# A change to a kernel

A Trainium2 kernel in raw Bass. Each change is traced through the code before it is run; then its result is given, and at the end why.

## The inputs

From the reference program:

~~~python
D_MODEL = 1024
BATCH = 1
SEQ = 512
DEPTH = 1
CHUNK = 64
N_META = 16
LEAD_PAD = 112
QBLOCK = 128
MIX_WIDTH = D_MODEL
RET_HEADS = 4
RET_DIM = MIX_WIDTH // 2 // RET_HEADS
DSA_HEADS = 8
DSA_OUT_DIM = MIX_WIDTH // 2 // DSA_HEADS
DSA_KV_DIM = 128
DSA_QK_DIM = DSA_KV_DIM
IDX_HEADS = 8
IDX_DIM = 64
DSA_TOPK_MAX = 256
ROPE_THETA = 10000.0
PEER_HEADS = 8
PEER_NKEYS = 128
PEER_N_EXPERTS = PEER_NKEYS * PEER_NKEYS
PEER_KEY_DIM = 256
PEER_TOPK = 16
PEER_BLOCK = 128
EPS = 1e-6
NEG = -1e30
SPLIT_SIZES = (RET_HEADS * RET_DIM,) * 4 + (DSA_HEADS * DSA_QK_DIM, DSA_KV_DIM, DSA_KV_DIM,
                                            IDX_HEADS * IDX_DIM, IDX_DIM, IDX_HEADS)
IN_WIDTH = sum(SPLIT_SIZES)
kernel_name = "hybrid_retention_dsa_peer_meta"
_drawn_inputs = setup_inputs
def setup_inputs(seed: int = 0) -> dict:
    key = jax.random.key(seed)
    ks = jax.random.split(key, 12)
    f32 = jnp.float32
    x = jax.random.normal(ks[0], (BATCH, SEQ, D_MODEL), f32)
    meta_tokens = jax.random.normal(ks[1], (N_META, D_MODEL), f32)
    norm_mix = 1.0 + 0.02 * jax.random.normal(ks[2], (DEPTH, D_MODEL), f32)
    w_in = jax.random.normal(ks[3], (DEPTH, D_MODEL, IN_WIDTH), f32) * D_MODEL ** -0.5
    w_uv = jax.random.normal(ks[4], (DEPTH, DSA_HEADS, DSA_KV_DIM, DSA_OUT_DIM), f32) * DSA_KV_DIM ** -0.5
    w_out = jax.random.normal(ks[5], (DEPTH, MIX_WIDTH, D_MODEL), f32) * MIX_WIDTH ** -0.5
    norm_ffn = 1.0 + 0.02 * jax.random.normal(ks[6], (DEPTH, D_MODEL), f32)
    peer_wq = jax.random.normal(ks[7], (DEPTH, D_MODEL, PEER_HEADS, PEER_KEY_DIM), f32) * D_MODEL ** -0.5
    peer_subkeys = jax.random.normal(ks[8], (DEPTH, PEER_HEADS, 2, PEER_NKEYS, PEER_KEY_DIM // 2), f32) * (PEER_KEY_DIM // 2) ** -0.5
    peer_u = jax.random.normal(ks[9], (DEPTH, PEER_N_EXPERTS, D_MODEL), f32) * D_MODEL ** -0.5
    peer_v = jax.random.normal(ks[10], (DEPTH, PEER_N_EXPERTS, D_MODEL), f32) * PEER_HEADS ** -0.5
    norm_final = 1.0 + 0.02 * jax.random.normal(ks[11], (D_MODEL,), f32)
    return {"x": x, "meta_tokens": meta_tokens, "norm_mix": norm_mix, "w_in": w_in,
            "w_uv": w_uv, "w_out": w_out, "norm_ffn": norm_ffn, "peer_wq": peer_wq,
            "peer_subkeys": peer_subkeys, "peer_u": peer_u, "peer_v": peer_v,
            "norm_final": norm_final}
def setup_inputs(seed=0):
    import zlib
    import numpy as np
    out = dict(_drawn_inputs(seed))
    spreads = {}
    factors = {}
    for name, (base, spread) in spreads.items():
        noise = np.random.default_rng([zlib.crc32(name.encode()), seed]).standard_normal(out[name].shape)
        drawn = base * np.exp(spread * noise) if base else spread * noise
        out[name] = __import__('jax').numpy.asarray(drawn.astype(out[name].dtype))
    for name, factor in factors.items():
        out[name] = (out[name] * factor).astype(out[name].dtype)
    return out
~~~

## The kernel

This version passes the check below. Parts that the changes do not touch are left out, as marked.

~~~python
from contextlib import ExitStack
import numpy as np
import concourse.bass as bass
from concourse import mybir
P = 128
D = 1024
KT = D // P
META = 16
FRAMES = 512
NB = FRAMES // P
ROWS = META + FRAMES
CHUNK = 64
# ... lines 13 to 16 left out
PEER_HEADS, NKEYS, PEER_TOPK = 8, 128, 16
# ... lines 18 to 39 left out
    ("rq", [(RQ, 512)], False),
    ("rg", [(RG, 512)], False),
]
MISC_W = 256 + IDX_DIM + IDX_HEADS
FIRST_SPLIT = 4
ROUND_COST = 150
# ... lines 46 to 52 stand in the diff
ZERO_COLS = 1536
ZERO_STORES = P * DENSE // ZERO_COLS
def tables():
    f = np.float32
    pos = np.concatenate([np.arange(META, ROWS), np.arange(META)]).astype(f)
    out = {}
# ... lines 59 to 78 left out
    out["ident"] = np.eye(P, dtype=f)
    out["iota"] = np.tile(np.arange(P, dtype=f), (P, 1))
    return out
def program(nc, io):
    with ExitStack() as ctx:
        in_phase, lasting = [], []
        def sem(name):
            in_phase.append(nc.alloc_semaphore(name))
            return in_phase[-1]
# ... lines 88 to 90 left out
        def free_semaphores():
            nc.clear_and_free_semaphores(list(in_phase))
            in_phase.clear()
            nc.all_engine_barrier()
        def sb(name, shape, dt=F32, c=None, side=None):
            return (c or ctx).enter_context(nc.sbuf_tensor(name, shape, dt, side=side))
        def sb_high(name, shape, dt=F32, c=None):
            return sb(name, shape, dt, c, "right")
        ident = sb("ident", [P, P])
# ... lines 100 to 106 stand in the diff
            mixed = sb("mixed", [P, NB, D], c=rows_ctx)
            ss_final = sb("ss_final", [P, NB], c=rows_ctx)
            with ExitStack() as c:
                st = dict(
                    rq_t=sb("rq_t", [P, RET_HEADS, FRAMES], c=c),
                    rk_t=sb("rk_t", [P, RET_HEADS, ROWS], c=c),
# ... lines 113 to 119 left out
                with ExitStack() as c2:
                    hi = sb("h_hi", [P, KT, ROWS], F32R, c=c2)
                    lo = sb("h_lo", [P, KT, ROWS], F32R, c=c2)
                    ws = WeightStream(c2, "in", lasting_sem, sb)
                    with ExitStack() as c3:
                        normed_inputs(c3, hi, lo, mixed, st, ws, **base)
                    with ExitStack() as c3:
                        project(c3, hi, lo, st, mixed, ws, **base)
                with ExitStack() as c2:
                    mixing(c2, st, mixed, **base)
            free_semaphores()
            h2 = mixed
            with ExitStack() as c:
                high = ExitStack()
                x_hi = sb_high("x_hi", [P, KT, FRAMES], F32R, c=high)
                x_lo = sb_high("x_lo", [P, KT, FRAMES], F32R, c=high)
# ... lines 136 to 141 stand in the diff
                    wq = TileStream(c3, "wq", lasting_sem, sb, psum, (0, 1))
                    ss = sb("ss_ffn", [P, NB], c=c3)
                    with ExitStack() as c4:
                        output_projection(c4, mixed, h2, x_hi, x_lo, ss, wq, ut, **base)
# ... lines 146 to 158 stand in the diff
def normed_inputs(c, hi, lo, mixed, st, ws, **base):
    spare = st["gate"][0:META].rearrange("p b n -> p (b n)")
    norm_rows(c, mixed, (spare[:, 0:D], spare[:, D:2 * D]), base["io"]["norm_mix"], hi, lo, None, "mix", ws=ws,
              **base)
def norm_rows(c, xs, meta, g_dram, hi, lo, sums, name, nc, io, sem, sb, psum, ident, iota, ws=None, **_):
    off = META if meta else 0
# ... lines 165 to 168 left out
    ss = sums if sums is not None else sb("ss_" + name, [P, nblk], c=c)
# ... lines 170 to 186 left out
    with nc.Block() as block:
        @block.sync
        def _(sp):
            if meta:
                sp.dma_start(ident[:], io["ident"]).then_inc(ident_in, 16)
                for b in range(NB):
                    sp.dma_start(xs[:, b], io["x"][b * P:(b + 1) * P, :]).then_inc(rows_in[b], 16)
                sp.dma_start(xm, io["meta_tokens"]).then_inc(rows_in[NB], 16)
            sp.dma_start(gcol[:], g_dram).then_inc(g_in, 16)
            if ws:
                for u in range(KT):
                    load_unit(sp, ws, u, in_unit(io, u))
            if meta:
                sp.dma_start(iota[:], io["iota"]).then_inc(iota_in, 16)
# ... lines 201 to 207 left out
        def _(dve):
            if meta:
                nc.vector.memset(ss[:], 1.0).then_inc(ss_init, 1)
                dve.wait_ge(squared, nblk)
            nc.vector.tensor_scalar(ss[:], ss[:], 1.0 / D, EPS, ALU.mult, ALU.add).then_inc(mean_done, 1)
            dve.wait_ge(root, 1)
            newton_rstd(nc, dve, sb, sem, c, name, rstd[:], ss[:], rstd_done)
            for b in range(NB):
                nc.vector.tensor_scalar(xn[:, b], xs[:, b], rstd[:, b:b + 1], None, ALU.mult).then_inc(scaled, 1)
            if meta:
                nc.vector.tensor_scalar(xmn, xm, rstd[0:META, NB:NB + 1], None, ALU.mult).then_inc(scaled, 1)
            dve.wait_ge(g_in, 16)
            for k in range(KT):
                dve.wait_ge(hi_done, k + 1)
                nc.vector.scalar_tensor_tensor(
                    out=lo[:, k, off:off + FRAMES], in0=psum[:, k % 4, :], scalar=gcol[:, k:k + 1],
                    in1=hi[:, k, off:off + FRAMES].bitcast(F32), op0=ALU.mult, op1=ALU.subtract).then_inc(lo_done, 1)
            if meta:
                dve.wait_ge(turned, KT + 1)
                nc.vector.tensor_tensor(mt[:], psum[:, 4, 0:KT * META].rearrange("p (k m) -> p k m", m=META),
                                        gcol[:].unsqueeze(2).broadcast_to([P, KT, META]), ALU.mult).then_inc(mt_done, 1)
# ... lines 229 to 231 left out
                nc.vector.tensor_tensor(lo[:, :, 0:META], mt[:], hi[:, :, 0:META].bitcast(F32),
                                        ALU.subtract).then_inc(mt_done, 1)
        @block.scalar
        def _(act):
            if meta:
# ... lines 237 to 239 left out
                for b in range(NB):
                    act.wait_ge(rows_in[b], 16)
                    nc.scalar.activation(xn[:, b], xs[:, b], ACT.Square, accum_out=ss[:, b:b + 1]).then_inc(squared, 1)
                act.wait_ge(rows_in[NB], 16)
                nc.scalar.activation(xmn, xm, ACT.Square, accum_out=ss[0:META, NB:NB + 1]).then_inc(squared, 1)
            act.wait_ge(mean_done, 1)
            nc.scalar.activation(rstd[:], ss[:], ACT.Sqrt).then_inc(root, 1)
# ... lines 247 to 278 left out
    def __init__(self, c, name, sem, sb, ring=WRING):
        self.ring = ring
# ... lines 281 to 295 left out
def split_hi(nc, act, ws, u, loads, w):
# ... lines 297 to 299 left out
    nc.scalar.activation(ws.hi[:, u % ws.ring, 0:w], ws.raw[:, u % RAWRING, 0:w], ACT.Copy).then_inc(ws.hi_done, 1)
def split_lo(eng_ops, eng, ws, u, w):
    eng.wait_ge(ws.hi_done, u + 1)
    eng_ops.tensor_tensor(ws.lo[:, u % ws.ring, 0:w], ws.raw[:, u % RAWRING, 0:w],
                            ws.hi[:, u % ws.ring, 0:w].bitcast(F32), ALU.subtract).then_inc(ws.lo_done, 1)
# ... lines 305 to 322 left out
def project(c, hi, lo, st, mixed, ws, nc, io, sem, sb, psum, ident, **_):
# ... lines 324 to 347 left out
    for ci, (name, _, meta) in enumerate(CHUNKS):
# ... lines 349 to 356 left out
    order = list(range(NB))[::-1]
# ... lines 358 to 390 left out
    with nc.Block() as block:
        @block.sync
        def _(sp):
            sp.dma_start(rope128[:], io["rope128"]).then_inc(tables_in, 16)
            sp.dma_start(rope64[:], io["rope64"]).then_inc(tables_in, 16)
# ... lines 396 to 474 left out
        def dve_add(dve, j):
# ... lines 476 to 481 left out
            if h == 0:
                nc.vector.tensor_scalar(r, relu[:, j % 4, 0:w], iw[:, b, 0:1], None, ALU.mult).then_inc(idx_added, 1)
            else:
                dve.wait_ge(idx_added, j - pieces(b)[0] + 1)
                nc.vector.scalar_tensor_tensor(out=r, in0=relu[:, j % 4, 0:w], scalar=iw[:, b, h:h + 1],
                                               in1=r, op0=ALU.mult, op1=ALU.add).then_inc(idx_added, 1)
        def dve_round(dve, q, t):
# ... lines 489 to 501 left out
            if t == ROUNDS - 1:
                nc.vector.tensor_scalar(r, r, TAKEN, NEG, ALU.not_equal, ALU.mult).then_inc(bias_done, 1)
# ... lines 504 to 519 left out
        def _(pool):
            u = FIRST_SPLIT
            for i, (ci, name, b) in enumerate(outs):
# ... lines 523 to 533 left out
                if name == "misc":
                    nc.gpsimd.tensor_tensor(rot[0:r, n % 2, 0:192], t_cos[0:r, n % 2, 0:192], t_sin[0:r, n % 2, 0:192], ALU.add)
                    nc.gpsimd.tensor_tensor(rot[0:r, n % 2, 192:256], t_cos[0:r, n % 2, 128:192],
                                            t_sin[0:r, n % 2, 128:192], ALU.add).then_inc(rot_done, 1)
                else:
                    nc.gpsimd.tensor_tensor(rot[0:r, n % 2, :], t_cos[0:r, n % 2, :], t_sin[0:r, n % 2, :],
                                            ALU.add).then_inc(rot_done, 1)
        @block.scalar
        def _(act):
            def copy_turned(i):
# ... lines 544 to 549 left out
                if name == "misc":
                    nc.scalar.activation(st["dk_t"][:, col:col + r], bank[:, 0:r], ACT.Copy)
                    nc.scalar.activation(ik_t[:, col:col + r], bank[:, P:P + r], ACT.Copy).then_inc(turned_copied, 1)
# ... lines 553 to 559 left out
                nc.scalar.activation(dst, v, ACT.Copy).then_inc(turned_copied, 1)
            def copy_plain(i):
# ... lines 562 to 564 left out
                slot = 0 if b == NB else b + 1
                if name == "rg":
                    nc.scalar.activation(st["gate"][:, b], bank, ACT.Silu).then_inc(copied, 1)
                elif name == "rv":
                    nc.scalar.activation(st["rv"][0:r, slot], bank[0:r], ACT.Copy).then_inc(copied, 1)
                else:
# ... lines 571 to 574 left out
                    nc.scalar.activation(st["dv"][0:r, slot], bank[0:r, P:2 * P], ACT.Copy).then_inc(copied, 1)
# ... lines 576 to 598 left out
def newton_rstd(nc, dve, sb, sem, c, name, rstd, var, done):
# ... lines 600 to 604 left out
    nc.vector.tensor_tensor(step[:], rstd, rstd, ALU.mult).then_inc(stepped, 1)
    dve.wait_ge(stepped, 2)
    nc.vector.tensor_tensor(step[:], step[:], var, ALU.mult).then_inc(stepped, 1)
    dve.wait_ge(stepped, 3)
    nc.vector.tensor_scalar(step[:], step[:], -0.5, 1.5, ALU.mult, ALU.add).then_inc(stepped, 1)
    dve.wait_ge(stepped, 4)
    nc.vector.tensor_tensor(rstd, rstd, step[:], ALU.mult).then_inc(done, 1)
    dve.wait_ge(done, 1)
def mixing(c, st, mixed, nc, io, sem, sb, psum, ident, **_):
# ... lines 614 to 637 left out
    HEADS = NB * DSA_HEADS
# ... lines 639 to 642 left out
    total = sb("att_total", [P, HEADS], c=c)
# ... lines 644 to 667 left out
    with nc.Block() as block:
        @block.sync
        def _(sp):
            sp.dma_start(decay_m[:], io["decay_meta"]).then_inc(meta_in, 16)
            for h in range(RET_HEADS):
                sp.dma_start(decay[:, h], io["decay"][:, h]).then_inc(tables_in[h], 16)
            sp.dma_start(w_uv[:], io["w_uv"]).then_inc(uv_in, 16)
# ... lines 675 to 747 left out
        def _(dve):
            def decays(h):
                dve.wait_ge(tables_in[h], 16)
                for j in range(NB + 1):
# ... lines 752 to 757 left out
                    nc.vector.tensor_tensor(ret_scores[0:m, h % 2, j, 0:w], psum[0:m, 4 + i % 4, 0:w],
                                            table[0:m, h, 0:w], ALU.mult).then_inc(decayed, 1)
# ... lines 760 to 766 left out
            def normalize(h):
                cols = slice(h * P, (h + 1) * P)
                for b in range(NB):
                    nc.vector.tensor_scalar(mixed[:, b, cols], sums[:, h, b * P:(b + 1) * P], moments[:, h, b, 0:1],
                                            rstd[:, h, b:b + 1], ALU.subtract, ALU.mult).then_inc(normed, 1)
# ... lines 772 to 774 left out
            def mask(i):
# ... lines 776 to 780 left out
                nc.vector.tensor_tensor_reduce(out=split(masked[:, i % 3, 0:w], b), in0=in_bank(2 * (i % 2), b),
                                               in1=split(st["bias"][:, b, 0:w], b), scale=1.0, scalar=TAKEN,
                                               op0=ALU.add, op1=ALU.max, accum_out=peak[:, i:i + 1]).then_inc(mask_done, 1)
                dve.wait_ge(mask_done, i + 1)
                nc.vector.tensor_scalar(shift[:, i:i + 1], peak[:, i:i + 1], -scale, None, ALU.mult).then_inc(shift_done, 1)
# ... lines 786 to 793 left out
            def finish(b):
                hs = slice(b * DSA_HEADS, (b + 1) * DSA_HEADS)
                dve.wait_ge(exp_done, (b + 1) * DSA_HEADS)
                nc.vector.reciprocal(inv[:, hs], total[:, hs]).then_inc(inv_done, 1)
                dve.wait_ge(inv_done, b + 1)
                dve.wait_ge(upped, (b + 1) * DSA_HEADS)
                nc.vector.tensor_tensor(mixed[:, b, MIX:D].rearrange("p (h d) -> p h d", d=DSA_OUT),
                                        psum[:, 7, :].rearrange("p (h d) -> p h d", d=DSA_OUT),
                                        inv[:, hs].unsqueeze(2).broadcast_to([P, DSA_HEADS, DSA_OUT]),
                                        ALU.mult).then_inc(att_done, 1)
# ... lines 804 to 811 left out
            nc.vector.tensor_scalar(var[:], moments[:, :, :, 1], EPS, None, ALU.add).then_inc(var_done, 1)
# ... lines 813 to 825 left out
        def _(act):
            for h in range(RET_HEADS):
                act.wait_ge(summed, h + 1)
                nc.scalar.activation(sums[:, h], psum[:, h, :], ACT.Copy).then_inc(sums_copied, 1)
            act.wait_ge(var_done, 1)
            nc.scalar.activation(rstd[:], var[:], ACT.Sqrt).then_inc(root, 1)
            for i in range(HEADS + 4):
                b = i // DSA_HEADS
                if i < HEADS:
# ... lines 835 to 838 left out
                    nc.scalar.activation(probs[:, i % 3, 0:w], masked[:, i % 3, 0:w], ACT.Exp, bias=shift[:, i:i + 1],
                                         scale=scale, accum_out=total[:, i:i + 1]).then_inc(exp_done, 1)
                if 3 <= i < HEADS + 3:
# ... lines 842 to 844 left out
                    nc.scalar.activation(out_t[:, (i - 3) % 2], psum[:, 6, 0:P], ACT.Copy).then_inc(out_copied, 1)
def output_projection(c, mixed, h2, m_hi, m_lo, ss, wq, ut, nc, io, sem, sb, psum, ident, **_):
# ... lines 847 to 857 left out
    with nc.Block() as block:
        @block.sync
        def _(sp):
            for u, (half, k) in enumerate(units):
                load_unit(sp, ws, u, [io["w_out"][k * P:(k + 1) * P, half * 512:half * 512 + 512]])
                if u == 3:
                    for b in range(NB):
                        sp.dma_start(x[:, b], io["x"][b * P:(b + 1) * P, :]).then_inc(x_in, 16)
# ... lines 866 to 897 left out
        def _(act):
            for k in range(KT):
                act.wait_ge(turned, k + 1)
                nc.scalar.activation(m_hi[:, k], psum[:, k % 4, :], ACT.Copy).then_inc(hi_done, 1)
# ... lines 902 to 909 left out
            for b in range(NB):
                act.wait_ge(added, NB + b + 1)
                nc.scalar.activation(x[:, b], h2[:, b], ACT.Square, accum_out=ss[:, b:b + 1]).then_inc(squared, 1)
        @block.vector
        def _(dve):
            for k in range(KT):
                dve.wait_ge(hi_done, k + 1)
                nc.vector.tensor_tensor(m_lo[:, k], psum[:, k % 4, :], m_hi[:, k].bitcast(F32), ALU.subtract).then_inc(lo_done, 1)
# ... lines 918 to 920 left out
            ut.split_lo(nc.vector, dve, 0, 0)
            dve.wait_ge(x_in, 16 * NB)
            for n in range(2 * NB):
                half, b = divmod(n, NB)
# ... lines 925 to 927 left out
                nc.vector.tensor_tensor(h2[:, b, cols], psum[:, bank, :], x[:, b, cols], ALU.add).then_inc(added, 1)
class TileStream:
    def __init__(self, c, name, sem, sb, psum, banks):
# ... lines 931 to 938 left out
        self.bank_read = sem("ts_bank_read_" + name)
    def load(self, sp, tiles, n, slot, e, first):
        if not first:
            sp.wait_ge(self.lo_done, n - 1)
        sp.dma_start(self.raw[:, slot], tiles[bass.ds(e, 1)].rearrange("o p k m -> p (o k) m")) \
            .then_inc(self.loaded[slot], 16)
    def split_hi(self, nc, act, n, slot, use, first):
        act.wait_ge(self.loaded[slot], use * 16)
        if not first:
            act.wait_ge(self.product_done, n - 1)
        nc.scalar.activation(self.hi[:, slot], self.raw[:, slot], ACT.Copy).then_inc(self.hi_done, 1)
    def split_lo(self, eng_ops, eng, n, slot):
        eng.wait_ge(self.hi_done, n + 1)
        eng_ops.tensor_tensor(self.lo[:, slot], self.raw[:, slot], self.hi[:, slot].bitcast(F32),
                              ALU.subtract).then_inc(self.lo_done, 1)
    def product(self, nc, pe, x_hi, x_lo, n, slot, first):
        pe.wait_ge(self.lo_done, n + 1)
        if not first:
            pe.wait_ge(self.bank_read, n - 1)
        for k in range(KT):
            last = three_pass(nc, self.bank[slot], self.hi[:, slot, k], self.lo[:, slot, k], x_hi[:, k], x_lo[:, k],
                              k == 0, k == KT - 1)
        last.then_inc(self.product_done, 1)
class UpTiles(TileStream):
    def __init__(self, c, name, sem, sb, psum, banks):
        super().__init__(c, name, sem, sb, psum, banks)
        self.out = sb("ut_out_" + name, [P, 2, FRAMES], c=c)
        self.stored = [sem(f"ut_stored_{name}{i}") for i in range(2)]
        self.sparse_stored = [sem(f"ut_sparse_stored_{name}{i}") for i in range(2)]
# ... lines 968 to 982 stand in the diff
    STEPS = NG * NB
    K = PEER_TOPK
    sub_keys = sb("sub_keys", [P, SETS, NKEYS], c=c)
    q_t = sb("q_t", [P, 2 * G, FRAMES], c=c)
    s = sb("key_scores", [P, 2, G, NKEYS], c=c)
    work = sb("key_work", [P, G, NKEYS], c=c)
# ... lines 989 to 992 left out
    best = sb("best", [P, NB, PEER_HEADS, K], c=c)
    place = sb("place", [P, NB, PEER_HEADS, K], U32, c=c)
    place_half = sb("place_half", [P, 2, PEER_HEADS, K], U32, c=c)
    place_f = sb("place_f", [P, 2, PEER_HEADS, K], c=c)
    idx_f = sb("idx_f", [P, 2, PEER_HEADS, 2, K], c=c)
    hit = sb("hit", [P, 2, 2, PEER_HEADS, K, K], c=c)
# ... lines 999 to 1005 stand in the diff
    keys_in = sem("keys_in")
    s_done = sem("s_done")
    s_copied = sem("s_copied")
    step = sem("route_step")
    s_read = sem("s_read")
# ... lines 1011 to 1022 left out
    for n in range(STEPS):
        q = min(SETS - j, (1, 1, 2, 0)[n % NB])
        m = min(sel_up - t, (1, 0, 0, 1)[n % NB] if n + G < SETS else (2, 1, 2, 1)[n % NB])
        queries.append(list(range(j, j + q)))
        ups.append(list(range(t, t + m)))
        j, t = j + q, t + m
    assert j == SETS and t == sel_up and STEPS == SETS
    with nc.Block() as block:
        @block.sync
        def _(sp):
            def load_q(j):
                wq.load(sp, io["peer_wq"], j, j % 2, j, j < 2)
            def next_up(t):
                ut.load(sp, io["peer_u"], t + 2, t % 2, t + 2, False)
                ut.store(sp, acts_d, acts_s, t, t % 2)
            def store_zeros(x):
                sp.dma_start(gates_d.rearrange("e p f -> e (p f)")[:, x * ZERO_COLS:(x + 1) * ZERO_COLS], zeros[:]).then_inc(zeroed, 16)
            sp.dma_start(sub_keys[:], io["sub_keys"]).then_inc(keys_in, 16)
# ... lines 1041 to 1054 left out
        def _(pe):
            def query(j):
                wq.product(nc, pe, x_hi, x_lo, j, j % 2, j < 2)
            def scores(n):
# ... lines 1059 to 1061 left out
                if b == 0:
                    pe.wait_ge(wq.bank_read, (g + 1) * G)
# ... lines 1064 to 1086 left out
        def _(act):
            def split_q(j):
                wq.split_hi(nc, act, j, j % 2, j // 2 + 1, j < 2)
            def copy_q(j):
                g, x = divmod(j, G)
                act.wait_ge(wq.product_done, j + 1)
                if g >= 2:
                    act.wait_ge(s_done, (g - 1) * NB)
                nc.scalar.activation(q_t[:, g % 2 * G + x], wq.bank[j % 2], ACT.Copy).then_inc(wq.bank_read, 1)
            def copy_scores(n):
# ... lines 1097 to 1099 left out
                nc.scalar.activation(s[:, n % 2].rearrange("p g m -> p (g m)"), psum[:, 2 + n % 4, :],
                                     ACT.Copy).then_inc(s_copied, 1)
# ... lines 1102 to 1125 left out
            for b in range(NB):
                nc.scalar.activation(gates[:, b], gates[:, b], ACT.Exp).then_inc(exped, 1)
# ... lines 1128 to 1131 left out
        def _(dve):
# ... lines 1133 to 1151 left out
            def rank_candidates(n):
                g, b = divmod(n, NB)
                dve.wait_ge(cand_done, n + 1)
                top16(2, lambda x: cand[:, n % 2, x], lambda x: cand_work[:, x], lambda x: best[:, b, 2 * g + x],
                      lambda x: place[:, b, 2 * g + x], cand_read)
            def low_u(t):
                ut.split_lo(nc.vector, dve, t, t % 2)
            def hits(b):
                nc.vector.tensor_scalar(place_half[:, 0], place[:, b], 4, None, ALU.logical_shift_right)
                settle(nc.vector.tensor_scalar(place_half[:, 1], place[:, b], K - 1, None, ALU.bitwise_and))
                nc.vector.tensor_copy(place_f[:], place_half[:])
                settle(nc.vector.tensor_copy(idx_f[:, b % 2].rearrange("p h t k -> p (h t) k"), top_i[:, b]))
                for t in range(2):
                    nc.vector.tensor_tensor(
                        hit[:, b % 2, t].rearrange("p h k j -> p (h k) j"),
                        place_f[:, t].rearrange("p h k -> p (h k)").unsqueeze(2).broadcast_to([P, PEER_HEADS * K, K]),
                        iota[:, 0:K].unsqueeze(1).broadcast_to([P, PEER_HEADS * K, K]), ALU.is_equal).then_inc(hit_done, 1)
            def sums(b):
                for t in range(2):
                    dve.wait_ge(mul_done, 2 * b + t + 1)
                    last = nc.vector.tensor_reduce(picked[:, b % 2, t], hit[:, b % 2, t], AX.X, ALU.add)
                last.then_inc(picked_done, 1)
                dve.wait_ge(picked_done, b + 1)
            def addresses(b):
                i1, i2 = (picked[:, b % 2, t].rearrange("p h k -> p (h k)") for t in range(2))
# ... lines 1177 to 1190 stand in the diff
                nc.vector.tensor_scalar(frame[:, b:b + 1], frame[:, 0:1], float(P * b), None, ALU.add)
            for n in range(STEPS):
                g, b = divmod(n, NB)
                dve.wait_ge(s_copied, n + 1)
                top16(G, lambda x: s[:, n % 2, x], lambda x: work[:, x], lambda x: top_v[:, b, g * G + x],
                      lambda x: top_i[:, b, g * G + x], s_read)
                if n:
                    rank_candidates(n - 1)
            dve.wait_ge(ut.lo_done, sel_up)
# ... lines 1200 to 1203 left out
            for b in range(NB):
                nc.vector.tensor_tensor(gates[:, b], best[:, b], best[:, b, :, 0:1].broadcast_to([P, PEER_HEADS, K]),
                                        ALU.subtract).then_inc(centered, 1)
            hits(0)
            for b in range(NB):
                dve.wait_ge(exped, b + 1)
                last = nc.vector.tensor_reduce(gsum[:, b], gates[:, b], AX.X, ALU.add)
            settle(last)
            settle(nc.vector.reciprocal(gsum[:], gsum[:]))
            for b in range(NB):
                last = nc.vector.tensor_tensor(gates[:, b], gates[:, b],
                                               gsum[:, b].unsqueeze(2).broadcast_to([P, PEER_HEADS, K]), ALU.mult)
# ... lines 1216 to 1229 left out
        def _(pool):
            def low_q(j):
                wq.split_lo(nc.gpsimd, pool, j, j % 2)
# ... lines 1233 to 1235 left out
            for t in ups[0][1:]:
                ut.split_lo(nc.gpsimd, pool, t, t % 2)
            for n in range(STEPS):
                g, b = divmod(n, NB)
# ... lines 1240 to 1245 left out
                for x in range(2):
                    head = 2 * g + x
                    last = nc.gpsimd.tensor_tensor(
                        cand[:, n % 2, x].rearrange("p (i j) -> p i j", j=K),
                        top_v[:, b, 2 * head].unsqueeze(2).broadcast_to([P, K, K]),
                        top_v[:, b, 2 * head + 1].unsqueeze(1).broadcast_to([P, K, K]), ALU.add)
                last.then_inc(cand_done, 1)
                for t in ups[n + 1] if n + 1 < STEPS else []:
                    ut.split_lo(nc.gpsimd, pool, t, t % 2)
            for b in range(NB):
                for t in range(2):
                    pool.wait_ge(hit_done, 2 * b + t + 1)
                    nc.gpsimd.tensor_tensor(hit[:, b % 2, t], hit[:, b % 2, t],
                                            idx_f[:, b % 2, :, t].unsqueeze(2).broadcast_to([P, PEER_HEADS, K, K]),
                                            ALU.mult).then_inc(mul_done, 1)
class DownTiles:
    RING = 4
# ... lines 1263 to 1301 stand in the diff
    v_hi_done = sem("v_hi_done")
    v_lo_done = sem("v_lo_done")
    coef_done = sem("coef_done")
    c_hi_done = sem("c_hi_done")
    c_lo_done = sem("c_lo_done")
    down_done = sem("down_done")
    bank_done = sem("down_bank_done")
    row_in = [sem(f"sparse_row_in{i}") for i in range(GATHERED)]
    picked_in = [sem(f"sparse_act_in{i}") for i in range(2)]
    weighed = sem("sparse_weighed")
    more_zero = sem("sparse_more_zero")
# ... lines 1313 to 1344 stand in the diff
                nc.vector.tensor_tensor(dn.weight[:, cols], dn.picked[:, cols],
                                        gates[:, NB - 1].rearrange("p h k -> p (h k)")[:, cols], ALU.mult).then_inc(weighed, 1)
                dve.wait_ge(weighed, body + 1)
            def add_row(j):
                r = j % GATHERED
                into = acc[:, NB - 1] if j % 2 else dn.more[:]
                dve.wait_ge(row_in[r], 16 * (j // GATHERED + 1))
                if j >= 2:
                    dve.wait_ge(row_added, j - 1)
                nc.vector.scalar_tensor_tensor(out=into, in0=dn.rows[:, r], scalar=dn.weight[:, j:j + 1], in1=into,
                                               op0=ALU.mult, op1=ALU.add).then_inc(row_added, 1)
            ut.split_lo(nc.vector, dve, R + 1, 1)
# ... lines 1357 to 1372 stand in the diff
                        weigh(j // BODY)
                    add_row(j)
            dve.wait_ge(row_added, SLOTS)
            nc.vector.tensor_tensor(acc[:, NB - 1], acc[:, NB - 1], dn.more[:], ALU.add).then_inc(acc_done, 1)
            for n in range(OUTS):
                b, half = divmod(n, 2)
                cols = slice(half * 512, half * 512 + 512)
                dve.wait_ge(bank_done, n + 1)
                nc.vector.tensor_tensor(acc[:, b, cols], psum[:, n, :], acc[:, b, cols], ALU.add).then_inc(acc_done, 1)
        @block.tensor
        def _(pe):
            def down(e, i, first, final):
                pe.wait_ge(c_lo_done, e + 1)
                for n in range(OUTS):
                    b, half = divmod(n, 2)
                    cols, dcols = slice(b * P, (b + 1) * P), slice(half * 512, half * 512 + 512)
                    last = three_pass(nc, psum[:, n, :], dn.c_hi[:, i, cols], dn.c_lo[:, i, cols],
                                      dn.v_hi[:, i, dcols], dn.v_lo[:, i, dcols], first, final)
# ... lines 1391 to 1394 left out
            with pe.Fori(0, TILES // 2) as it:
                for par in range(2):
                    ut.product(nc, pe, x_hi, x_lo, it * 2 + (R + par), par, False)
            for i in range(RING):
                down(i, i, i == 0, False)
            with pe.Fori(1, NKEYS // RING - 1) as it:
                for i in range(RING):
                    down(it * RING + i, i, False, False)
            for i in range(RING):
                down(NKEYS - RING + i, i, False, i == RING - 1)
# ... lines 1405 to 1412 stand in the diff
                    ut.split_hi(nc, act, R + n + 2, n % 2, (R + n) // 2 + 2, False)
            def split_down(e):
                i = e % RING
                act.wait_ge(v_in[e % RAW], 16 * (e // RAW + 1))
# ... lines 1417 to 1433 stand in the diff
            for at, b in enumerate([NB - 1] + list(range(DENSE_BLOCKS))):
                act.wait_ge(acc_done, 1 + 2 * at)
                nc.scalar.activation(dn.rows[:, 0], acc[:, b], ACT.Square,
                                     accum_out=ss[:, b:b + 1]).then_inc(squared, 1)
# ... lines 1438 to 1476 stand in the diff
            gate_cells = gates_d.rearrange("e p f -> (e p f)").unsqueeze(1)
            act_cells = acts_s.rearrange("e p f -> (e p f)").unsqueeze(1)
            def gather_row(j):
                r = j % GATHERED
                if j >= GATHERED:
                    pool.wait_ge(row_added, j - GATHERED + 1)
                nc.gpsimd.indirect_dma_start(
                    dn.rows[:, r], None, v_rows,
                    bass.IndirectOffsetOnAxis(places["v_row"][:, j:j + 1], 0)).then_inc(row_in[r], 16)
            def gather_act(j):
                nc.gpsimd.indirect_dma_start(
                    dn.picked[:, j:j + 1], None, act_cells,
                    bass.IndirectOffsetOnAxis(places["act_at"][:, j:j + 1], 0)).then_inc(picked_in[j // BODY % 2], 16)
# ... lines 1490 to 1503 stand in the diff
            for i in range(2):
                pool.wait_ge(ut.sparse_stored[i], 16 * (NKEYS // 2))
            for j in range(BODY):
                gather_act(j)
            for j in range(GATHERED // 2, GATHERED):
# ... lines 1509 to 1511 left out
            for j in range(GATHERED, SLOTS):
                gather_row(j)
                if j + BODY < SLOTS:
                    gather_act(j + BODY)
def final_norm(c, h, ss, g, g_in, nc, io, sem, sb, **_):
# ... lines 1517 to 1522 left out
    stored = sem("final_stored")
    with nc.Block() as block:
        @block.sync
        def _(sp):
            for b in range(NB):
                sp.wait_ge(scaled, b + 1)
                sp.dma_start(io["out"][b * P:(b + 1) * P, :], y[:, b]).then_inc(stored, 16)
            sp.wait_ge(stored, 16 * NB)
        @block.scalar
        def _(act):
            act.wait_ge(mean_done, 1)
            nc.scalar.activation(rstd[:], ss[:], ACT.Sqrt).then_inc(root, 1)
        @block.vector
        def _(dve):
            nc.vector.tensor_scalar(ss[:], ss[:], 1.0 / D, EPS, ALU.mult, ALU.add).then_inc(mean_done, 1)
            dve.wait_ge(root, 1)
            newton_rstd(nc, dve, sb, sem, c, "final", rstd[:], ss[:], rstd_done)
            dve.wait_ge(g_in, 16)
            for b in range(NB):
                nc.vector.scalar_tensor_tensor(out=y[:, b], in0=h[:, b], scalar=rstd[:, b:b + 1], in1=g[:],
                                               op0=ALU.mult, op1=ALU.mult).then_inc(scaled, 1)
def layout(inputs):
    col = lambda g: np.ascontiguousarray(g.reshape(KT, P).T)
    a = {
# ... lines 1547 to 1553 left out
        "peer_wq": inputs["peer_wq"].reshape(KT, P, 2 * PEER_HEADS, KEY_HALF).transpose(2, 1, 0, 3),
# ... lines 1555 to 1561 left out
def kernel(**inputs):
# ... lines 1563 to 1566 left out
    io = {k: nc.dram_tensor("in_" + k, v.shape, F32, kind="ExternalInput").ap() for k, v in arrays.items()}
    io["out"] = nc.dram_tensor("out", (FRAMES, D), F32, kind="ExternalOutput").ap()
# ... lines 1569 to 1571 left out
~~~

## The check

Each version is built for the chip and then run in the instruction-level simulator with its race detector on. The run must end, and the outputs must be finite and agree with the reference within bounds. A version can fail by a data race, a semaphore race, a deadlock, NaN or inf, wrong values, a read of memory that it has not written, or a refusal by the build. The simulator fills memory that was never written with NaN and refuses most reads of bytes that still belong to an earlier tile. The race detector takes semaphore waits and drains, with what follows from them, as order. Queue order serves between TensorE's matmuls and transposes, except in the row-tile case below; on another engine it does not order a compute instruction's write after an earlier compute instruction's read, whatever the distance. It also counts as data races, when nothing orders them, two engines on one PSUM bank and 32-partition quadrant, reads included; two matmuls from different row tiles of one tiling mode into one bank and quadrant; and two Pool instructions in which different Q7 cores both read or both write the same 16 partitions, the cores being counted from each operand's start partition. A wait on an engine's compute instruction covers its earlier compute instructions. Most reads of SBUF or PSUM bytes last written under another tensor's name are refused, padding included.

## Change 1, to the kernel above

~~~diff
--- before.py
+++ after.py
@@ -46,7 +46,6 @@
 WRING = 16
 RAWRING = 4
 ROUTE_TILES = 24
-RESIDENT = 16
 DENSE_BLOCKS = NB - 1
 DENSE = DENSE_BLOCKS * P
 SLOTS = PEER_HEADS * PEER_TOPK
@@ -100,7 +99,7 @@
         iota = sb("iota", [P, P])
         psum = ctx.enter_context(nc.psum_tensor("psum", [P, 8, 512], F32))
         gates_d = nc.dram_tensor("gate_map", (NKEYS, P, DENSE), F32, kind="Internal").ap()
-        acts_d = nc.dram_tensor("up_acts", (NKEYS - RESIDENT, P, DENSE), F32, kind="Internal").ap()
+        acts_d = nc.dram_tensor("up_acts", (NKEYS, P, DENSE), F32, kind="Internal").ap()
         acts_s = nc.dram_tensor("up_acts_sparse", (NKEYS, P, P), F32, kind="Internal").ap()
         base = dict(nc=nc, io=io, sem=sem, sb=sb, psum=psum, ident=ident, iota=iota, gates_d=gates_d, acts_d=acts_d, acts_s=acts_s)
         with ExitStack() as rows_ctx:
@@ -136,6 +135,7 @@
                 ut = UpTiles(high, "u", lasting_sem, sb_high, psum, (6, 7))
                 places = dict(v_row=sb("v_row", [P, SLOTS], U32, c=c), act_at=sb("act_at", [P, SLOTS], U32, c=c),
                               gate_at=sb("gate_at", [P, DENSE_BLOCKS, SLOTS], U32, c=c))
+                expert = sb("expert", [P, DENSE_BLOCKS, SLOTS], c=c)
                 gates = sb("gates", [P, NB, PEER_HEADS, PEER_TOPK], c=c)
                 zeroed = lasting_sem("gates_zeroed")
                 with ExitStack() as c3:
@@ -146,13 +146,13 @@
                     with ExitStack() as c4:
                         norm_rows(c4, h2, None, io["norm_ffn"], x_hi, x_lo, ss, "ffn", **base)
                     with ExitStack() as c4:
-                        route(c4, x_hi, x_lo, places, gates, zeroed, wq, ut, **base)
+                        route(c4, x_hi, x_lo, places, expert, gates, zeroed, wq, ut, **base)
                 high.close()
                 g_final = sb_high("g_final", [P, D], c=c)
                 g_final_in = lasting_sem("g_final_in")
                 with ExitStack() as c2:
                     dn = DownTiles(c2, sb, sb_high)
-                    experts(c2, x_hi, x_lo, h2, places, gates, zeroed, ut, dn, ss_final, g_final, g_final_in, **base)
+                    experts(c2, x_hi, x_lo, h2, places, expert, gates, zeroed, ut, dn, ss_final, g_final, g_final_in, **base)
                 with ExitStack() as c2:
                     final_norm(c2, h2, ss_final, g_final, g_final_in, **base)
             nc.clear_and_free_semaphores(in_phase + lasting)
@@ -968,15 +968,14 @@
     def gelu(self, nc, act, n, slot):
         act.wait_ge(self.product_done, n + 1)
         if n >= 2:
-            act.wait_ge(self.stored[slot], 16 * min(n // 2, (NKEYS - RESIDENT) // 2))
+            act.wait_ge(self.stored[slot], 16 * (n // 2))
             act.wait_ge(self.sparse_stored[slot], 16 * (n // 2))
         nc.scalar.activation(self.out[:, slot], self.bank[slot], ACT.Gelu).then_inc(self.bank_read, 1)
     def store(self, sp, acts_d, acts_s, n, slot):
         sp.wait_ge(self.bank_read, n + 1)
-        if n < NKEYS - RESIDENT:
-            sp.dma_start(acts_d[n], self.out[:, slot, 0:DENSE]).then_inc(self.stored[slot], 16)
+        sp.dma_start(acts_d[n], self.out[:, slot, 0:DENSE]).then_inc(self.stored[slot], 16)
         sp.dma_start(acts_s[n], self.out[:, slot, DENSE:FRAMES]).then_inc(self.sparse_stored[slot], 16)
-def route(c, x_hi, x_lo, places, gates, zeroed, wq, ut, nc, io, sem, sb, psum, ident, iota, gates_d, acts_d, acts_s, **_):
+def route(c, x_hi, x_lo, places, expert, gates, zeroed, wq, ut, nc, io, sem, sb, psum, ident, iota, gates_d, acts_d, acts_s, **_):
     G = 4
     SETS = 2 * PEER_HEADS
     NG = SETS // G
@@ -999,7 +998,7 @@
     picked = sb("picked", [P, 2, 2, PEER_HEADS, K], c=c)
     zeros = sb("zeros", [P, ZERO_COLS], c=c)
     gsum = sb("gate_sum", [P, NB, PEER_HEADS], c=c)
-    expert = sb("expert", [P, SLOTS], c=c)
+    sparse_expert = sb("sparse_expert", [P, SLOTS], c=c)
     diag = sb("frame_diag", [P, P], c=c)
     frame = sb("frame", [P, NB], c=c)
     zeros_done = sem("zeros_done")
@@ -1177,14 +1176,15 @@
                 if b >= DENSE_BLOCKS:
                     nc.vector.scalar_tensor_tensor(out=places["v_row"][:], in0=i1, scalar=float(NKEYS), in1=i2,
                                                    op0=ALU.mult, op1=ALU.add)
-                nc.vector.scalar_tensor_tensor(out=expert[:], in0=i2, scalar=float(P), in1=i1,
+                number = expert[:, b] if b < DENSE_BLOCKS else sparse_expert[:]
+                nc.vector.scalar_tensor_tensor(out=number, in0=i2, scalar=float(P), in1=i1,
                                                op0=ALU.mult, op1=ALU.add).then_inc(placed, 1)
                 dve.wait_ge(placed, b + 1)
                 if b < DENSE_BLOCKS:
-                    nc.vector.tensor_scalar(places["gate_at"][:, b], expert[:], float(DENSE), frame[:, b:b + 1],
+                    nc.vector.tensor_scalar(places["gate_at"][:, b], number, float(DENSE), frame[:, b:b + 1],
                                             ALU.mult, ALU.add)
                 else:
-                    nc.vector.tensor_scalar(places["act_at"][:], expert[:], float(P), frame[:, 0:1], ALU.mult, ALU.add)
+                    nc.vector.tensor_scalar(places["act_at"][:], number, float(P), frame[:, 0:1], ALU.mult, ALU.add)
             settle(nc.vector.tensor_tensor(diag[:], ident[:], iota[:], ALU.mult))
             settle(nc.vector.tensor_reduce(frame[:, 0:1], diag[:], AX.X, ALU.add))
             for b in range(1, NB):
@@ -1263,39 +1263,34 @@
     RAW = 8
     GATHERED = 8
     def __init__(self, c, sb, sb_high):
-        self.resident = sb("resident_coef", [P, RESIDENT, DENSE], c=c)
-        self.up_gate = sb("up_gate", [P, 2, DENSE], c=c)
         self.v_raw = sb("v_raw", [P, self.RAW, D], c=c)
         self.v_hi = sb("v_hi", [P, self.RING, D], F32R, c=c)
         self.v_lo = sb("v_lo", [P, self.RING, D], F32R, c=c)
         self.c_hi = sb("c_hi", [P, self.RING, DENSE], F32R, c=c)
         self.c_lo = sb("c_lo", [P, self.RING, DENSE], F32R, c=c)
+        self.total = sb("gate_total", [P, DENSE_BLOCKS, SLOTS], c=c)
+        self.same = sb("same_expert", [P, 2, SLOTS], c=c)
         self.rows = sb_high("sparse_rows", [P, self.GATHERED, D], c=c)
-        self.act_in = sb_high("act_in", [P, self.RAW, DENSE], c=c)
-        self.gate_in = sb_high("gate_in", [P, self.RAW, DENSE], c=c)
-        self.coef = sb_high("coef", [P, 2, DENSE], c=c)
+        self.act_in = sb("act_in", [P, self.RAW, DENSE], c=c)
+        self.gate_in = sb("gate_in", [P, self.RAW, DENSE], c=c)
+        self.coef = sb("coef", [P, 2, DENSE], c=c)
         self.more = sb_high("sparse_more", [P, D], c=c)
         self.picked = sb_high("sparse_act", [P, SLOTS], c=c)
         self.weight = sb_high("sparse_weight", [P, SLOTS], c=c)
-def experts(c, x_hi, x_lo, acc, places, gates, zeroed, ut, dn, ss, g_final, g_final_in, nc, io, sem, sb, psum, ident, iota, gates_d,
+def experts(c, x_hi, x_lo, acc, places, expert, gates, zeroed, ut, dn, ss, g_final, g_final_in, nc, io, sem, sb, psum, ident, iota, gates_d,
             acts_d, acts_s, **_):
     R = ROUTE_TILES
     TILES = NKEYS - R
-    FIRST_KEPT = TILES - RESIDENT
     RING, RAW, GATHERED = dn.RING, dn.RAW, dn.GATHERED
     BODY = GATHERED
     FIRST_ROW = 10
+    TOTALS = 10
     OUTS = 2 * DENSE_BLOCKS
     EARLY = RING
-    LEAD = TILES - 2 * EARLY
-    assert FIRST_KEPT < LEAD
-    per_head = SLOTS // PEER_HEADS
-    order = list(range(NKEYS - RESIDENT, NKEYS)) + list(range(NKEYS - RESIDENT))
     ndense = NB - DENSE_BLOCKS
     assert ndense == 1
+    totalled = sem("gates_totalled")
     scattered = [sem(f"gates_scattered{b}") for b in range(DENSE_BLOCKS)]
-    up_gate_in = [sem(f"up_gate_in{i}") for i in range(2)]
-    kept = sem("coef_kept")
     v_in = [sem(f"d_v_in{i}") for i in range(RAW)]
     act_in = [sem(f"d_act_in{i}") for i in range(RAW)]
     gate_in = [sem(f"d_gate_in{i}") for i in range(RAW)]
@@ -1313,32 +1308,34 @@
     row_added = sem("sparse_row_added")
     acc_done = sem("acc_done")
     squared = sem("acc_squared")
+    def place(m):
+        h, rest = divmod(m, DENSE_BLOCKS * PEER_TOPK)
+        b, k = divmod(rest, PEER_TOPK)
+        return b, h * PEER_TOPK + k
     def rows_by(e):
         return min(SLOTS, max(0, e - FIRST_ROW) * SLOTS // (NKEYS - FIRST_ROW - RING))
-    def kept_at(n):
-        return n - FIRST_KEPT
     with nc.Block() as block:
         @block.vector
         def _(dve):
-            def keep(n):
-                k = kept_at(n)
-                dve.wait_ge(ut.bank_read, R + n + 1)
-                dve.wait_ge(up_gate_in[k % 2], 16 * (k // 2 + 1))
-                nc.vector.tensor_tensor(dn.resident[:, k], ut.out[:, n % 2, 0:DENSE], dn.up_gate[:, k % 2],
-                                        ALU.mult).then_inc(kept, 1)
+            def total_gate(m, b, j):
+                if m >= 2:
+                    dve.wait_ge(totalled, m - 1)
+                nc.vector.scalar_tensor_tensor(out=dn.same[:, j % 2], in0=expert[:, b], scalar=expert[:, b, j:j + 1],
+                                               in1=gates[:, b].rearrange("p h k -> p (h k)"), op0=ALU.is_equal,
+                                               op1=ALU.mult, accum_out=dn.total[:, b, j:j + 1]).then_inc(totalled, 1)
             def product(e):
-                i, use = e % RAW, (e - RESIDENT) // RAW + 1
+                i, use = e % RAW, e // RAW + 1
                 dve.wait_ge(act_in[i], 16 * use)
                 dve.wait_ge(gate_in[i], 16 * use)
-                dve.wait_ge(c_lo_done, e - 1)
+                if e >= 2:
+                    dve.wait_ge(c_lo_done, e - 1)
                 nc.vector.tensor_tensor(dn.coef[:, e % 2], dn.act_in[:, i], dn.gate_in[:, i], ALU.mult).then_inc(coef_done, 1)
             def low(e):
                 i = e % RING
-                raw_c = dn.resident[:, e] if e < RESIDENT else dn.coef[:, e % 2]
                 dve.wait_ge(v_hi_done, e + 1)
                 nc.vector.tensor_tensor(dn.v_lo[:, i], dn.v_raw[:, e % RAW], dn.v_hi[:, i].bitcast(F32), ALU.subtract).then_inc(v_lo_done, 1)
                 dve.wait_ge(c_hi_done, e + 1)
-                nc.vector.tensor_tensor(dn.c_lo[:, i], raw_c, dn.c_hi[:, i].bitcast(F32), ALU.subtract).then_inc(c_lo_done, 1)
+                nc.vector.tensor_tensor(dn.c_lo[:, i], dn.coef[:, e % 2], dn.c_hi[:, i].bitcast(F32), ALU.subtract).then_inc(c_lo_done, 1)
             def weigh(body):
                 cols = slice(body * BODY, (body + 1) * BODY)
                 dve.wait_ge(picked_in[body % 2], 16 * BODY * (body // 2 + 1))
@@ -1357,16 +1354,16 @@
             for n in range(TILES):
                 if n + 2 < TILES:
                     ut.split_lo(nc.vector, dve, n + (R + 2), n % 2)
-                if n >= FIRST_KEPT:
-                    keep(n)
-                if n >= LEAD and (n - LEAD) % 2:
-                    low((n - LEAD) // 2)
+                for m in range(n * TOTALS, min((n + 1) * TOTALS, DENSE_BLOCKS * SLOTS)):
+                    total_gate(m, *place(m))
+            for e in range(EARLY):
+                product(e)
+                low(e)
             dve.wait_ge(ut.product_done, NKEYS)
             nc.vector.memset(dn.more[:], 0.0).then_inc(more_zero, 1)
             dve.wait_ge(more_zero, 1)
             for e in range(EARLY, NKEYS):
-                if e >= RESIDENT:
-                    product(e)
+                product(e)
                 low(e)
                 for j in range(rows_by(e), rows_by(e + 1)):
                     if j % BODY == 0:
@@ -1405,8 +1402,6 @@
         @block.scalar
         def _(act):
             def finish_up(n):
-                if n >= FIRST_KEPT + 2:
-                    act.wait_ge(kept, kept_at(n) - 1)
                 ut.gelu(nc, act, R + n, n % 2)
             def next_split(n):
                 if n + 2 < TILES:
@@ -1417,17 +1412,14 @@
                 if e >= RING:
                     act.wait_ge(down_done, e - RING + 1)
                 nc.scalar.activation(dn.v_hi[:, i], dn.v_raw[:, e % RAW], ACT.Copy).then_inc(v_hi_done, 1)
-                if e < RESIDENT:
-                    act.wait_ge(kept, e + 1)
-                    nc.scalar.activation(dn.c_hi[:, i], dn.resident[:, e], ACT.Copy).then_inc(c_hi_done, 1)
-                else:
-                    act.wait_ge(coef_done, e - RESIDENT + 1)
-                    nc.scalar.activation(dn.c_hi[:, i], dn.coef[:, e % 2], ACT.Copy).then_inc(c_hi_done, 1)
+                act.wait_ge(coef_done, e + 1)
+                nc.scalar.activation(dn.c_hi[:, i], dn.coef[:, e % 2], ACT.Copy).then_inc(c_hi_done, 1)
             for n in range(TILES):
+                if n == TILES - 1:
+                    for e in range(EARLY):
+                        split_down(e)
                 finish_up(n)
                 next_split(n)
-                if n >= LEAD and (n - LEAD) % 2 == 0:
-                    split_down((n - LEAD) // 2)
             for e in range(EARLY, NKEYS):
                 split_down(e)
             load_root_table(nc, sb, c, "down", ident)
@@ -1438,39 +1430,36 @@
                 act.wait_ge(squared, at + 1)
         @block.sync
         def _(sp):
-            def load_up_gate(n):
-                k = kept_at(n)
-                if k == 0:
-                    for b in range(DENSE_BLOCKS):
-                        sp.wait_ge(scattered[b], 16 * SLOTS)
-                if k >= 2:
-                    sp.wait_ge(kept, k - 1)
-                sp.dma_start(dn.up_gate[:, k % 2], gates_d[R + n]).then_inc(up_gate_in[k % 2], 16)
             def load_v(e):
                 if e >= RAW:
                     sp.wait_ge(v_lo_done, e - RAW + 1)
-                sp.dma_start(dn.v_raw[:, e % RAW], io["peer_v"][:, order[e]]).then_inc(v_in[e % RAW], 16)
+                sp.dma_start(dn.v_raw[:, e % RAW], io["peer_v"][:, e]).then_inc(v_in[e % RAW], 16)
             def load_coef(e):
                 i = e % RAW
-                if e - RESIDENT >= RAW:
-                    sp.wait_ge(coef_done, e - RESIDENT - RAW + 1)
-                sp.dma_start(dn.act_in[:, i], acts_d[order[e]]).then_inc(act_in[i], 16)
-                sp.dma_start(dn.gate_in[:, i], gates_d[order[e]]).then_inc(gate_in[i], 16)
+                if e >= RAW:
+                    sp.wait_ge(coef_done, e - RAW + 1)
+                sp.dma_start(dn.act_in[:, i], acts_d[e]).then_inc(act_in[i], 16)
+                sp.dma_start(dn.gate_in[:, i], gates_d[e]).then_inc(gate_in[i], 16)
             for n in range(TILES):
                 if n + 2 < TILES:
                     ut.load(sp, io["peer_u"], R + n + 2, n % 2, R + n + 2, False)
-                if FIRST_KEPT <= n + 1 < TILES:
-                    load_up_gate(n + 1)
-                if n == LEAD - 2:
+                if n == TILES - 2:
                     for e in range(RAW):
                         load_v(e)
+                    for b in range(DENSE_BLOCKS):
+                        sp.wait_ge(scattered[b], 16 * SLOTS)
+                    for i in range(2):
+                        sp.wait_ge(ut.stored[i], 16 * (RAW // 2))
+                    for e in range(RAW):
+                        load_coef(e)
                 ut.store(sp, acts_d, acts_s, R + n, n % 2)
             sp.wait_ge(ut.product_done, NKEYS)
             sp.dma_start(g_final[:], io["norm_final"][0:1, :].broadcast_to([P, D])).then_inc(g_final_in, 16)
+            for i in range(2):
+                sp.wait_ge(ut.stored[i], 16 * (NKEYS // 2))
             for e in range(RAW, NKEYS):
                 load_v(e)
-                if e >= RESIDENT:
-                    load_coef(e)
+                load_coef(e)
         @block.gpsimd
         def _(pool):
             v_rows = io["peer_v"].rearrange("a b d -> (a b) d")
@@ -1490,14 +1479,15 @@
             def scatter_gate(b, j):
                 nc.gpsimd.indirect_dma_start(
                     gate_cells, bass.IndirectOffsetOnAxis(places["gate_at"][:, b, j:j + 1], 0),
-                    gates[:, b].rearrange("p h k -> p (h k)")[:, j:j + 1], None, compute_op=ALU.add).then_inc(scattered[b], 16)
+                    dn.total[:, b, j:j + 1], None).then_inc(scattered[b], 16)
             pool.wait_ge(zeroed, 16 * ZERO_STORES)
-            for h in range(PEER_HEADS):
-                for b in range(DENSE_BLOCKS):
-                    if h:
-                        pool.wait_ge(scattered[b], 16 * per_head * h)
-                    for k in range(per_head):
-                        scatter_gate(b, h * per_head + k)
+            for m in range(DENSE_BLOCKS * SLOTS):
+                b, j = place(m)
+                h, k = divmod(j, PEER_TOPK)
+                if h and k == 0:
+                    pool.wait_ge(scattered[b], 16 * PEER_TOPK * h)
+                pool.wait_ge(totalled, m + 1)
+                scatter_gate(b, j)
             pool.wait_ge(ut.product_done, NKEYS)
             for j in range(GATHERED // 2):
                 gather_row(j)
~~~

### Trace

1. Hunks in order.
 - `RESIDENT` goes. `acts_d` grows from 112 to 128 tiles.
 - `expert` `[P, 3, 128]` is added beside `places` and passed to `route` and `experts`.
 - `gelu` and `store` treat all 128 tiles alike, through `stored[slot]`.
 - In `route`, `sparse_expert` serves block 3 and `expert[:, b]` the dense blocks.
 - `DownTiles` drops `resident` and `up_gate`, adds `total` and `same`, and moves `act_in`, `gate_in` and `coef` from the right side to the left.
 - In `experts`, VectorE drops `keep` and gains `total_gate` (semaphore `totalled`). Products run for every e.
 - ScalarE runs four `split_down` calls before the last `finish_up`.
 - SP loads eight v tiles and eight coefficient pairs at n = TILES-2.
 - Pool scatters `dn.total` as a plain write instead of accumulating `gates`.

2. Right-side reuse. `high.close()` frees `x_hi`, `x_lo` and `ut` while `experts` still reads them. Right-side bytes: 16384 + 16384, three stream buffers of 8192 (2 slots × 4096), and `out` at 4096, giving 61440. Is a new right-side tensor touched early? `g_final`, `rows`, `more`, `picked` and `weight` take 41984 bytes. Their first writes follow `sp.wait_ge(ut.product_done, NKEYS)`, the same wait on Pool, and the same wait ahead of the DVE memset. The early-written `act_in`, `gate_in` and `coef` are now on the left.

3. Does the left side reach the live right side? `ident` and `iota` 1024, `mixed` 16384, `ss_final` 16, `places` 2560, `expert` 1536, `gates` 2048: 23568. Then `v_raw` 32768, `v_hi` and `v_lo` 32768, `c_hi` and `c_lo` 12288, `total` 1536, `same` 1024, `act_in` and `gate_in` 24576, `coef` 3072: 131600. With 61440 that is 193040. The Trainium skill's SBUF page gives about 208 KiB usable, 212992, so about 19 KiB separates them.

4. Space in `route`. From 23568: `wq` 24576, `ss_ffn` 16, `sub_keys` 8192, `q_t` 16384, `s` 4096, `work` 2048: 78880. Lines 989 to 992 are left out. The names used later (`top_v`, `top_i`, `cand`, `cand_work`) suggest 14336, giving 93216. `best` and `place` 4096, `place_half` and `place_f` 2048, `idx_f` 2048, `hit` 32768, `picked` 2048: 136224. `zeros` 6144, then `gsum`, `sparse_expert`, `diag` and `frame` 1168: 143536. Adding 61440 gives 204976, about 8 KB spare.

5. Zero stores. Pool waits on `zeroed` only in `experts`. `total_gate` writes without that wait. `zeros` is at about 136224 to 142368; `total` and `same` are at 101392 to 103952, and all of `dn` on the left ends at 131600. No overlap by this estimate.

6. Expert numbers. For b=0, `number = expert[:, 0]`, written with `placed` +1, then `dve.wait_ge(placed, 1)` before `gate_at` reads it. Block 3 uses `sparse_expert` and waits for 4. The numbers are i2*128+i1 < 16384, exact in fp32. The printed gate multiplications precede the address work, so the placed waits cover them for the later VectorE reads.

7. `total_gate`. Operands are `[P,128]` fp32 in SBUF with a `[P,1]` fp32 scalar, and `accum_out` goes to one column of `total`. The ops are is_equal, then mult, so the accumulator adds the gates of equal experts. The Trainium skill does not say how this instruction picks its reduction. With two elementwise ops already named, a sum is the natural reading. Trips: m=0 gives b 0, j 0; m=16 gives b 1, j 0; m=48 gives b 0, j 16; m=383 gives b 2, j 127. `j % 2` equals `m % 2`, and the wait for m-1 covers trip m-2, the previous user of that `same` slot. Ten per tile finishes all 384 during n=38.

8. Scatter. Pool waits for `totalled` at m+1 in the same m order, so column j is complete. Do plain writes of a repeated expert collide? Partitions name different frames, so one DMA's indices are unique. One head's 16 pairs are distinct. Across heads, at h=1, k=0 Pool waits `scattered[b]` at 256; at h=7 it waits at 1792. Duplicates are thus ordered, and each carries the same sum, so overwriting gives what accumulation gave. The initial zeros are ordered by the `zeroed` wait.

9. Up stores. Tile 24 in slot 0 waits for `stored[0]` = 192, twelve even stores. Tile 127 waits for 63*16 on slot 1, met by tile 125. Each slot's next store follows a gelu that waited for the previous one, so increments on one semaphore do not mix.

10. SP at n=102. It issues v loads 0 to 7, waits for `scattered[b]` at 2048, then `ut.stored[i]` at 64, which covers tiles 0 to 7. The coefficient loads then read finished DRAM tiles. For e=8 to 127, SP first waits for both `stored` at 1024, all 128 stores. Slot reuse at e=8 waits `coef_done` 1; at e=127, 120. `v_raw` waits `v_lo_done` likewise.

11. Is there a cycle at the tail? ScalarE at n=103 does `split_down(0)`, needing `coef_done` 1. DVE reaches `product(0)` after n=103; its last `split_lo`, at n=101, needs the hi split that ScalarE issued at its n=101. `product(0)` needs SP's n=102 loads, which need scatters dependent only on `zeroed` and n ≤ 38 of DVE. SP reaches n=102 after store(101), requiring `bank_read` 126. PE tile 127 needs `bank_read` 126 too, so it does not wait for the delayed gelu. Store(102) needs 127, already given. `split_down(3)` needs no `down_done`. No cycle.

12. Coefficient ring. `product(2)` waits `c_lo_done` 1, and `low(0)` waited `c_hi_done` 1, so both readers of `coef[0]` are done. `low(e)` sees `coef` through `coef_done`, ScalarE, then `c_hi_done`. At e=4 ScalarE waits `down_done` 1, and DVE inherits it before overwriting `v_lo` and `c_lo`. At e=127 the wait is 124.

13. Removed waits. The `kept` wait in `finish_up` guarded `ut.out` against DVE reads, and those reads are gone. The `up_gate_in` waits go with their buffer. The resident tile order is gone; v, activations and gates all use e, and PE sums e 0 to 127 with first and last flags unchanged.

14. No fault was established. The riskiest new access is the plain scatter of repeated experts, closed by `pool.wait_ge(scattered[b], 16 * PEER_TOPK * h)` and by equal totals. Remaining doubts are the accumulator's reduction and the left-out allocations. The forecast is a pass.

Verdict before the run: it passes the check (chance of passing: 86 in 100).

### Result

The version passed the check. It also gave the right result on a Trainium2 chip.

## Why change 1 passed

A near version failed with a data race:

~~~text
RaceCondition: Single-core race (core 0)
WRITE(gate_map) without proper synchronization with prior op WRITE(gate_map) that updates gates_scattered0 to 48, but this WRITE only waited on gates_scattered0 >= 0. Both are SDMA packets (numbered per (queue, engine) ring, over the whole run, in the order their producers registered them): prior is packet #2 on SWDGE queue 0 (qPoolDynamic) engine 7; current is packet #23 on SWDGE queue 0 (qPoolDynamic) engine 7: same ring (engine 7), but no packet from #2 up to (not including) #23 carries DMB or WB, and a bit on the later packet itself orders nothing before it. Remedy: DMB or WB on the earlie [cut]
[cut]
~~~

From that version to this one:

~~~diff
--- before.py
+++ after.py
@@ -1274,5 +1274,5 @@
         self.act_in = sb("act_in", [P, self.RAW, DENSE], c=c)
         self.gate_in = sb("gate_in", [P, self.RAW, DENSE], c=c)
-        self.coef = sb_high("coef", [P, 2, DENSE], c=c)
+        self.coef = sb("coef", [P, 2, DENSE], c=c)
         self.more = sb_high("sparse_more", [P, D], c=c)
         self.picked = sb_high("sparse_act", [P, SLOTS], c=c)
@@ -1309,4 +1309,8 @@
     acc_done = sem("acc_done")
     squared = sem("acc_squared")
+    def place(m):
+        h, rest = divmod(m, DENSE_BLOCKS * PEER_TOPK)
+        b, k = divmod(rest, PEER_TOPK)
+        return b, h * PEER_TOPK + k
     def rows_by(e):
         return min(SLOTS, max(0, e - FIRST_ROW) * SLOTS // (NKEYS - FIRST_ROW - RING))
@@ -1314,6 +1318,5 @@
         @block.vector
         def _(dve):
-            def total_gate(b, j):
-                m = b * SLOTS + j
+            def total_gate(m, b, j):
                 if m >= 2:
                     dve.wait_ge(totalled, m - 1)
@@ -1353,5 +1356,5 @@
                     ut.split_lo(nc.vector, dve, n + (R + 2), n % 2)
                 for m in range(n * TOTALS, min((n + 1) * TOTALS, DENSE_BLOCKS * SLOTS)):
-                    total_gate(*divmod(m, SLOTS))
+                    total_gate(m, *place(m))
             for e in range(EARLY):
                 product(e)
@@ -1480,6 +1483,10 @@
             pool.wait_ge(zeroed, 16 * ZERO_STORES)
             for m in range(DENSE_BLOCKS * SLOTS):
+                b, j = place(m)
+                h, k = divmod(j, PEER_TOPK)
+                if h and k == 0:
+                    pool.wait_ge(scattered[b], 16 * PEER_TOPK * h)
                 pool.wait_ge(totalled, m + 1)
-                scatter_gate(*divmod(m, SLOTS))
+                scatter_gate(b, j)
             pool.wait_ge(ut.product_done, NKEYS)
             for j in range(GATHERED // 2):
~~~

The easiest place to break is the change from an accumulating scatter to a plain write of `dn.total`. The same expert can be picked under several heads for one frame, so several DMAs can write one cell of `gates_d`.

Pool keeps them apart with `pool.wait_ge(scattered[b], 16 * PEER_TOPK * h)`: 256 before head 1 and 1792 before head 7. At that point exactly 16h DMAs of block b have been issued, so the count is reached only when all have landed. Within a head the 16 pairs are distinct, and partitions hold different frames.

The near version scattered with `scatter_gate(*divmod(m, SLOTS))` and no wait on `scattered`. Its message matches: a write to `gate_map` raising `gates_scattered0` to 48, the third scatter of block 0, followed by a write that waited only for `>= 0`. The later write is likely from head 1; the message does not name it.

The skill's DMA page states the rule: two DMAs on one engine and queue are not ordered, and the completion semaphore is. The kernel before the change had the same per-head wait, around accumulating scatters.

The values hold because each duplicate carries the sum over all slots of its expert. `place(m)` drives both engines, so `totalled` at m+1 covers the column scattered.

The trace in hindsight. The forecast was right. Step 8 decided it: "at h=1, k=0 Pool waits `scattered[b]` at 256", and steps 7 and 8 together show that every duplicate carries the same sum. The stream sizes used in steps 2 to 5 rest on left-out allocations, and step 4 guesses `top_v` to `cand_work`. Step 6 rests on left-out lines for when the gates are final, and step 8 for `top16` giving distinct picks. Step 7 guessed that the accumulator adds. The result settles these for this run, the chip's correct output included: it fits, the sum is right, and the early writes do no harm.

To carry over. When an accumulating indirect scatter becomes a plain write, check that duplicate cells across DMAs still have a completion wait between them and that every duplicate carries the full total.
